# A change to a kernel

A Trainium2 kernel in raw Bass for eight cores. Each change is traced through the code before it is run; then its result is given, and at the end why.

## The inputs

From the reference program:

~~~python
D_MODEL = 1024
BATCH = 1
SEQ = 512
DEPTH = 1
CTX_LEN = 256
GRID_W = 64
A_HEADS = 8
A_DH = 64
A_DV = 2 * A_DH
A_WIDTH = A_HEADS * A_DV
H_HEADS = 8
H_DK = 128
H_DV = 128
H_WIDTH = H_HEADS * H_DV
CHUNK = 64
Q_BLOCK = 128
ROPE_BASE = 10000.0
EPS = 1e-6
IN_COLS = (
    ("attn_k", A_HEADS * 2 * A_DH),
    ("attn_v", A_WIDTH),
    ("hgrn_i", H_WIDTH),
    ("hgrn_f_fwd", H_HEADS * H_DK),
    ("hgrn_f_bwd", H_HEADS * H_DK),
    ("attn_q", A_HEADS * 2 * A_DH),
    ("hgrn_q", H_HEADS * H_DK),
    ("attn_z", A_WIDTH),
    ("hgrn_z", H_WIDTH),
    ("merge_gate", 2 * D_MODEL),
)
IN_WIDTH = (4 * A_HEADS * A_DH + A_WIDTH + H_WIDTH + 3 * H_HEADS * H_DK
            + A_WIDTH + H_WIDTH + 2 * D_MODEL)
kernel_name = "hybrid_diffattn_hgrn2_dit_layer"
_drawn_inputs = setup_inputs
def setup_inputs(seed: int = 0) -> dict:
    key = jax.random.key(seed)
    ks = jax.random.split(key, 24)
    D = D_MODEL
    def nrm(k, shape, s):
        return jax.random.normal(k, shape, jnp.float32) * s
    return {
        "x": nrm(ks[0], (BATCH, SEQ, D), 1.0),
        "c": nrm(ks[1], (BATCH, D), 1.0),
        "ctx": nrm(ks[2], (BATCH, CTX_LEN, D), 1.0),
        "c_ctx": nrm(ks[3], (D,), 1.0),
        "w_mod": nrm(ks[4], (DEPTH, D, 3 * D), D ** -0.5),
        "b_mod": nrm(ks[5], (DEPTH, 3 * D), 0.02),
        "norm_gain": 1.0 + nrm(ks[6], (DEPTH, D), 0.02),
        "w_in": nrm(ks[7], (DEPTH, D, IN_WIDTH), D ** -0.5),
        "q_norm_gain": 1.0 + nrm(ks[8], (DEPTH, A_DH), 0.02),
        "k_norm_gain": 1.0 + nrm(ks[9], (DEPTH, A_DH), 0.02),
        "lambda_q1": nrm(ks[10], (DEPTH, A_DH), 0.1),
        "lambda_k1": nrm(ks[11], (DEPTH, A_DH), 0.1),
        "lambda_q2": nrm(ks[12], (DEPTH, A_DH), 0.1),
        "lambda_k2": nrm(ks[13], (DEPTH, A_DH), 0.1),
        "subln_gain": 1.0 + nrm(ks[14], (DEPTH, A_DV), 0.02),
        "hgrn_lb_fwd": nrm(ks[15], (DEPTH + 1, H_HEADS * H_DK), 0.5),
        "hgrn_lb_bwd": nrm(ks[16], (DEPTH + 1, H_HEADS * H_DK), 0.5),
        "hgrn_norm_gain": 1.0 + nrm(ks[17], (DEPTH, H_DV), 0.02),
        "w_br_attn": nrm(ks[18], (DEPTH, A_WIDTH, D), A_WIDTH ** -0.5),
        "w_br_hgrn": nrm(ks[19], (DEPTH, H_WIDTH, D), H_WIDTH ** -0.5),
        "w_out": nrm(ks[20], (DEPTH, D, D), D ** -0.5),
    }
def setup_inputs(seed=0):
    import zlib
    import numpy as np
    out = dict(_drawn_inputs(seed))
    spreads = {}
    factors = {'b_mod': 3.099,
     'norm_gain': 7.153,
     'q_norm_gain': 8.0,
     'k_norm_gain': 8.0,
     'lambda_q1': 8.0,
     'lambda_q2': 4.428,
     'subln_gain': 8.0,
     'hgrn_lb_fwd': 8.0,
     'hgrn_lb_bwd': 8.0,
     'hgrn_norm_gain': 8.0}
    for name, (base, spread) in spreads.items():
        noise = np.random.default_rng([zlib.crc32(name.encode()), seed]).standard_normal(out[name].shape)
        drawn = base * np.exp(spread * noise) if base else spread * noise
        out[name] = jnp.asarray(drawn.astype(out[name].dtype))
    for name, factor in factors.items():
        out[name] = (out[name] * factor).astype(out[name].dtype)
    return out
~~~

## The kernel

This version passes the check below. Parts that the changes do not touch are left out, as marked.

~~~python
from contextlib import ExitStack
import concourse.bass as bass
from concourse import mybir
F32 = mybir.dt.float32
F32R = mybir.dt.float32r
I32 = mybir.dt.int32
ALU = mybir.AluOpType
ACT = mybir.ActivationFunctionType
AX = mybir.AxisListType
CORES = 8
P = 128
D = 1024
KB = D // P
TC = 256
TL = 512
T = TL + TC
TOK = TL // CORES
NEAR = TL // 2 - TOK
FAR = TL // 2
TILES = T // P
HEADS = 8
DH = 64
HO = HEADS * TOK
LEVELS = 6
UC = 256
RING = 3
SLOTS = 3
# ... lines 28 to 30 left out
LAM_INIT = 0.8 - 0.6
COL = {"k": 0, "v": 1024, "i": 2048, "f": 3072, "b": 4096, "q": 5120, "hq": 6144, "zA": 7168, "zH": 8192,
# ... lines 33 to 44 stand in the diff
TAIL = units_of("v", "wbh", "wba", "wo")
OWN = MOD + units_of("hq", "q", "zH", "zA", "gA", "gH") + TAIL
FINISHED = ("hq", "q", "zH", "zA", "gA", "gH", "gv", "i", "wbh", "wba", "wo")
def first_steps():
    steps, waiting, own = [], [], iter(units_of("hq", "q", "zH", "zA", "gA", "gH"))
    def step(*what):
        steps.append(what)
        while waiting:
            steps.append(("join",) + waiting.pop())
    def product():
# ... lines 55 to 79 stand in the diff
            steps.append(("kT", i - 2))
        if 2 <= i < 2 + LEVELS + 1:
            step("intra", i - 2)
    product()
# ... lines 84 to 93 stand in the diff
        UNITS.append(("k", _s[1] // 3))
# ... lines 95 to 111 stand in the diff
    if m >= FIRST_TAIL:
        return m - FIRST_TAIL in (2, 6, 8, 13)
    return False
# ... lines 115 to 118 left out
        self.eng, self.sem, self.n = eng, sem, 0
# ... lines 120 to 123 left out
def hybrid_layer(nc, a, out):
    with ExitStack() as ctx:
        def sem(name):
            return ctx.enter_context(nc.semaphore(name))
# ... lines 128 to 136 left out
        small = place("small", [P, SMALL_COLS])
        masks = place("masks", [TOK, LEVELS + 1, TOK], I32)
        wraw = [place(f"wraw{i}", [P, KB, UC]) for i in range(RING)]
        prod = place("prod", [P, 2, UC])
        qbd = place("qbd", [P, HEADS, P])
        hq = place("hq", [P, HO])
        HOWN = top[0]
        hown = place("hown", [P, KB, 2, TOK], F32R)
# ... lines 145 to 155 left out
        ssx = place("ssx", [P, TILES])
# ... lines 157 to 166 left out
        hT = place("hT", [P, KB, 2, T], F32R)
# ... lines 168 to 177 left out
        wsplit = [place(f"wsplit{i}", [P, 2, KB, UC], F32R) for i in range(SLOTS)]
        wtail = [wsplit[0], wsplit_s, wsplit[1], wsplit_w, wsplit[2]]
# ... lines 180 to 193 left out
        htmp = place("htmp", [P, 4, T], offset=scans)
        kn = place("kn", [P, 2, 2 * UC])
        sqx = place("sqx", [P, D], offset=top[0] - 4096)
# ... lines 197 to 216 left out
        xt = place("xt", [P, TILES, D])
# ... lines 218 to 230 left out
        ident = c["ident"]
        cc = c["cc"].rearrange("p (k c) -> p k c", c=2)
        PS = ctx.enter_context(nc.psum_tensor("PS", [P, 8, 512], F32))
# ... lines 234 to 240 stand in the diff
        plain_used, gacc_ready = sem("plain_used"), sem("gacc_ready")
        prod_ready, prod_copied = sem("prod_ready"), sem("prod_copied")
        joined, own_free = sem("joined"), sem("own_free")
        dve_chain, act_chain, pool_chain = sem("dve_chain"), sem("act_chain"), sem("pool_chain")
# ... lines 245 to 251 stand in the diff
        silu_ready, kp_ready = sem("silu_ready"), sem("kp_ready")
        at_ready, at_copied = sem("at_ready"), sem("at_copied")
        qss_ready, qroot_ready, qu_ready = sem("qss_ready"), sem("qroot_ready"), sem("qu_ready")
        qrot_ready, qcos_ready, qbd_ready = sem("qrot_ready"), sem("qcos_ready"), sem("qbd_ready")
        mix_ready, mix_used, levels_ready, intra_used = (sem("mix_ready"), sem("mix_used"), sem("levels_ready"),
# ... lines 257 to 265 left out
        wT_ready, wTh_ready = sem("wT_ready"), sem("wTh_ready")
        wTl_ready, zsig_ready = sem("wTl_ready"), sem("zsig_ready")
        gv_ready, o_copied = sem("gv_ready"), sem("o_copied")
        oss_ready, oroot_ready = sem("oss_ready"), sem("oroot_ready")
        y_ready, yh_ready, yl_ready = sem("y_ready"), sem("yh_ready"), sem("yl_ready")
# ... lines 271 to 278 stand in the diff
                m, c0, w = a["w_mod"], 2 * D + u * UC, UC
            elif what in ("wbh", "wba", "wo"):
                m, c0, w = a[{"wbh": "w_br_hgrn", "wba": "w_br_attn", "wo": "w_out"}[what]], u * UC, UC
            else:
# ... lines 283 to 289 stand in the diff
            return UNITS.index(unit)
# ... lines 291 to 297 stand in the diff
        def split_wait(eng, m):
# ... lines 299 to 306 stand in the diff
            eng.wait_ge(joined, OWN.index((what, 3)) + 1)
# ... lines 308 to 319 stand in the diff
                        lo_wait(sp, SPLIT.index(before))
                    elif before in PLAIN:
                        sp.wait_ge(plain_used, PLAIN.index(before) + 1)
                    else:
                        sp.wait_ge(gacc_ready, UNITS[before][1] + 1)
                if RAW[n] >= RING and n >= len(MOD):
# ... lines 326 to 332 stand in the diff
                    sp.wait_ge(hk_ready, 2 * TILES)
                    sp.dma_start(xo[:], a["x_own"]).then_inc(xo_in, 16)
            for i, ks in enumerate((slice(0, 6), slice(6, KB))):
                sp.wait_ge(out_ready, i + 1)
# ... lines 337 to 341 left out
        def _(pe):
            mm = nc.tensor.matmul
            def mm3(dst, xh, xl, yh, yl, first, last):
                mm(dst, xh, yh, start=first, stop=False)
                mm(dst, xh, yl, start=False, stop=False)
                return mm(dst, xl, yh, start=False, stop=last)
# ... lines 348 to 353 stand in the diff
                dst = ps[3 + o % 2][:, 0:UC]
                for k in range(KB):
                    mm(dst, both(k), split_buffer(m)[:, 0, k, :], start=(k == 0), stop=False)
                    last = mm(dst, both(k), split_buffer(m)[:, 1, k, :], start=False, stop=(k == KB - 1))
                last.then_inc(prod_ready, 1)
            def mod_product(u):
                o = OWN.index(("mod", u))
                m = split_index("mod", u)
                lo_wait(pe, m)
                if o >= 2:
                    pe.wait_ge(prod_copied, o - 1)
                dst = ps[3 + o % 2][0:4, 0:UC]
                for k in range(KB):
                    cond = ccs[:, k, :, :].rearrange("p a c -> p (a c)")
                    mm(dst, cond, split_buffer(m)[:, 0, k, :], start=(k == 0), stop=False)
                    last = mm(dst, cond, split_buffer(m)[:, 1, k, :], start=False, stop=(k == KB - 1))
                last.then_inc(prod_ready, 1)
            def mod_join(u):
# ... lines 372 to 382 stand in the diff
                o = OWN.index((what, u))
                pe.wait_ge(prod_copied, o + 1)
                if what == "v":
                    for cb in range(2):
                        j = 2 * u + cb
                        for part in range(2):
                            last = mm(ps[6][:, j * TOK:(j + 1) * TOK],
                                      prod_v[:, o % 2, (2 * cb + part) * P:(2 * cb + part + 1) * P], c["sel"],
                                      start=(part == 0), stop=(part == 1))
                    last.then_inc(joined, 1)
# ... lines 393 to 398 stand in the diff
                for cb in range(2):
                    j = 2 * u + cb
# ... lines 401 to 416 left out
            def attention_values(u):
# ... lines 418 to 421 left out
                for cb in range(2):
                    dst = ps[3 + o % 2][:, cb * UC:(cb + 1) * UC].rearrange("p (a c) -> p a c", a=2)
                    for k in range(KB):
                        if u == 0 and cb == 0:
                            pe.wait_ge(sum_lower, k + 1)
# ... lines 427 to 457 stand in the diff
                    pe.wait_ge(at_copied, h)
# ... lines 459 to 469 left out
            def x_transposes(t):
                pe.wait_ge(diag_ready, t // 2 + 1)
                if t >= 2:
                    pe.wait_ge(xT_copied, t - 1)
                b = 5 * (t % 2)
                for k in range(KB):
# ... lines 476 to 492 stand in the diff
                if bk == 0:
                    lo_wait(pe, m)
# ... lines 495 to 517 left out
            def intra(st):
# ... lines 519 to 523 left out
                for h in range(HEADS):
                    t = slice(h * TOK, (h + 1) * TOK)
# ... lines 526 to 531 stand in the diff
                    gate_b_logits(*at)
# ... lines 533 to 648 left out
        def _(act):
            link = Chain(act, act_chain)
# ... lines 651 to 669 stand in the diff
                rows = slice(0, 4 if what == "mod" else P)
                act.wait_ge(prod_ready, o + 1)
                if o >= 2:
                    act.wait_ge(joined, o - 1)
                if what == "v":
                    dst, src = prod_v[:, o % 2, :], ps[3 + o % 2]
                else:
                    dst, src = prod[rows, o % 2, :], ps[3 + o % 2][rows, 0:UC]
# ... lines 678 to 688 stand in the diff
                  ACT.Copy).then_inc(xT_last, 1)
            def modulate(k):
                act.wait_ge(mod_final, k // 2 + 1)
                act.wait_ge(xT_copied, 4)
                act.wait_ge(xT_last, 2)
                if k >= 4:
                    h_wait(act, k - 4)
                src = xnT[:, k, 0, :]
# ... lines 697 to 721 stand in the diff
                s = h % 2
                if h >= 2:
                    act.wait_ge(at_ready, h - 1)
                act.wait_ge(f_ready, h + 1)
# ... lines 726 to 774 left out
            def kT_copy(i):
# ... lines 776 to 779 left out
                f(kT[:, 2 * j:2 * j + 2, bk * 2 * P:(bk + 1) * 2 * P],
                  ps[6].rearrange("p (h t) -> p h t", h=2), ACT.Copy).then_inc(kT_copied, 1)
# ... lines 782 to 794 stand in the diff
                elif what == "join" and at[1] == 3:
# ... lines 796 to 891 left out
        def _(dve):
            link = Chain(dve, dve_chain)
            v = nc.vector
            def bc(ap, shape):
# ... lines 896 to 909 stand in the diff
            v.memset(qbd[:], 0.0)
            v.memset(lamv[:], 1.0)
            dve.wait_ge(small_in, 16)
            lbs = c["lb"].rearrange("p (d l h) -> p d l h", d=2, l=2)
            v.tensor_tensor(lbd[:], lbs[:, :, 1, :], lbs[:, :, 0, :], ALU.subtract).then_inc(lb_ready, 1)
# ... lines 915 to 918 left out
            def weighted(dst, w, k):
                if k == 0:
                    return v.tensor_scalar(dst, w, cc[:, 0, 0:1], None, ALU.mult)
                return v.scalar_tensor_tensor(dst, w, cc[:, k, 0:1], dst, ALU.mult, ALU.add)
# ... lines 923 to 945 stand in the diff
                    last = v.tensor_scalar(rms_diag[:, t, :], ident, rrx[:, t:t + 1], None, ALU.mult)
                last.then_inc(diag_ready, 1)
            def xT_copy(t):
# ... lines 949 to 984 stand in the diff
            v.tensor_tensor(cosl, cosl, bc(g, [P, 4, DH]), ALU.mult)
# ... lines 986 to 988 left out
            v.tensor_scalar(gqs[:], c["gq"], DH ** -0.5, None, ALU.mult)
            v.tensor_scalar(gAs[:], c["gA"], 1.0 - LAM_INIT, None, ALU.mult)
# ... lines 991 to 1002 left out
                v.scalar_tensor_tensor(K[:, 0:NEAR], K[:, 0:NEAR], omf, c["mf"], ALU.mult, ALU.mult)
# ... lines 1004 to 1011 left out
            def decays_b(h):
                s, o = h % 2, slice(h * TOK, (h + 1) * TOK)
                dve.wait_ge(b_copied, h + 1)
                omb = om[:, 1, h:h + 1]
                K, F, C = kb[:, s, :], keep, cum
                v.tensor_scalar(gate_k[:, 1, o], gate_k[:, 1, o], omb, None, ALU.mult)
                v.scalar_tensor_tensor(K[:, 0:NEAR], K[:, 0:NEAR], omb, c["mb"], ALU.mult, ALU.mult)
                link(v.tensor_scalar(K[:, NEAR:], K[:, NEAR:], omb, None, ALU.mult))
                v.tensor_scalar(gate_f[:, 1, o], gate_k[:, 1, o], -1.0, 1.0, ALU.mult, ALU.add)
                link(v.tensor_scalar(F[:], K, -1.0, 1.0, ALU.mult, ALU.add))
                Ff, Fb = gate_f[:, 0, o], gate_f[:, 1, o][:, ::-1]
                v.tensor_tensor_scan(qcum[:, 0, :], Ff, Ff, 1.0, ALU.mult, ALU.min)
                v.tensor_tensor_scan(qcum[:, 1, ::-1], Fb, Fb, 1.0, ALU.mult, ALU.min)
                link(v.tensor_tensor_scan(C[:, 1:KB_N + 1], F[:], F[:], 1.0, ALU.mult, ALU.min))
                v.tensor_tensor(K, K, C[:, 0:KB_N], ALU.mult)
                if h == 0:
                    dve.wait_ge(silu_ready, 1)
                if h >= 2:
                    dve.wait_ge(at_ready, h - 1)
                v.tensor_tensor(qdec[:, s, :, :], qcum[:], bc(hq[:, o].unsqueeze(1), [P, 2, TOK]),
                                ALU.mult).then_inc(kp_ready, 1)
# ... lines 1033 to 1053 left out
            def key_norm(i):
# ... lines 1055 to 1064 left out
                    v.tensor_tensor(maps(kn[:, s, :]), maps(unit_k[:]), bc(c["gk"].unsqueeze(1), [P, 8, DH]),
                                    ALU.mult).then_inc(kn_ready, 1)
                    return
                for t in range(2):
# ... lines 1069 to 1075 left out
                    last = v.tensor_tensor(maps(cosp[:, at]), maps(unit_k[:, at]),
                                           bc(cosl[:, 2 * bk + t:2 * bk + t + 1, :], [P, 4, DH]), ALU.mult)
                link(last)
# ... lines 1079 to 1089 stand in the diff
                elif what == "join" and at[1] == 3:
                    if at[0] in ("hq", "zH", "zA"):
# ... lines 1092 to 1097 stand in the diff
                        key_norm(at[0] - 1)
                    if at[0] % 3 == 2:
# ... lines 1100 to 1110 left out
                elif what == "qrot":
                    dve.wait_ge(qrot_ready, 1)
                    link(v.tensor_tensor(by_head(qsin[:]), by_head(ps[5]), bc(c["sino"].unsqueeze(1), [P, HEADS, TOK]),
                                         ALU.mult))
                    dve.wait_ge(qcos_ready, 1)
                    for m in range(2):
                        r = slice(m * DH, (m + 1) * DH)
                        last = v.tensor_tensor(qbd[r, :, m * TOK:(m + 1) * TOK], by_head(qsin[r, :]),
# ... lines 1119 to 1135 left out
                v.tensor_scalar(cmat[:, h % 2, :], c["sel"], coef[:, h:h + 1], None, ALU.mult).then_inc(c_ready, 1)
# ... lines 1137 to 1164 left out
                    v.tensor_tensor(gatev[:], ps[7][:, 0:KB], c["bm"][:, 2 * KB:3 * KB], ALU.add).then_inc(own_free, 1)
# ... lines 1166 to 1198 left out
            v.tensor_tensor(mH[:], ps[7], zg["gH"][:], ALU.mult).then_inc(own_free, 1)
# ... lines 1200 to 1202 left out
            link(v.tensor_tensor(mT[:], ps[7], zg["gA"][:], ALU.mult))
# ... lines 1204 to 1217 left out
        def _(pool):
            link = Chain(pool, pool_chain)
# ... lines 1220 to 1223 left out
            def split_lo(m):
                n = SPLIT[m]
                pool.wait_ge(hi_ready, m + 1)
# ... lines 1227 to 1248 stand in the diff
                return (odd_tot if l % 2 else gate_f)[:, d, 0:HO >> l]
            def levels_start():
                pool.wait_ge(kp_ready, HEADS)
                link(g.tensor_tensor(mixK[:], gate_k[:, 0, :], gate_k[:, 1, :], ALU.add))
                pool.sem_inc(levels_ready, 1)
                for d in range(2):
                    last = g.tensor_tensor(gate_q[:, d, :], hq[:], gate_f[:, d, :], ALU.mult)
                link(last)
                pool.sem_inc(levels_ready, 1)
            def level_join(l):
# ... lines 1259 to 1261 left out
                for d in range(2):
# ... lines 1263 to 1268 left out
                    last = g.tensor_tensor(tot(l + 1, d), tt[:, :, 0], tt[:, :, 1], ALU.mult)
                link(last)
                pool.sem_inc(levels_ready, 1)
            def key_rsqrt(i):
                pool.wait_ge(ssn_ready, i + 1)
                if i >= 2:
# ... lines 1275 to 1291 stand in the diff
                                    c["coso"].unsqueeze(1).to_broadcast([P, HEADS, TOK]), ALU.mult
                                    ).then_inc(qcos_ready, 1)
# ... lines 1294 to 1301 left out
def core_order(r):
    import numpy as np
    turned = r >= CORES // 2
    q = CORES - 1 - r if turned else r
    first = q * TOK
    after = np.arange(first + TOK, TL // 2)
# ... lines 1308 to 1320 left out
def shape_constants():
# ... lines 1322 to 1329 left out
    pairs = (j[:, None] // DH == j[None, :] // DH).astype(np.float32)
    sel = (j[:, None] % TOK == i[None, :]).astype(np.float32)
    rot = np.zeros((P, P), np.float32)
# ... lines 1333 to 1335 left out
    return masks, np.eye(P, dtype=np.float32), pairs, sel, rot
def build_program():
    nc = bass.Bass("TRN2", target_bir_lowering=False)
    def dram(name, shape, dt=F32, kind="ExternalInput"):
        return nc.dram_tensor(name, shape, dt, kind=kind).ap()
# ... lines 1341 to 1347 stand in the diff
    return nc
def kernel(x, c, ctx, c_ctx, w_mod, b_mod, norm_gain, w_in, q_norm_gain, k_norm_gain, lambda_q1, lambda_k1, lambda_q2,
# ... lines 1350 to 1356 left out
    x, ctx, w_in = np.asarray(x)[0], np.asarray(ctx)[0], np.asarray(w_in)[0]
    masks, ident, pairs, sel, rot = shape_constants()
    cos, sin = rope_tables()
    sign = np.repeat(np.array([-1, 1, -1, 1], np.float32), DH // 4)
    wf, wb = w_in[:, COL["f"]:COL["f"] + D], w_in[:, COL["b"]:COL["b"] + D]
    lbf = np.stack([columns(v) for v in np.asarray(hgrn_lb_fwd)], 1)
    lbb = np.stack([columns(v) for v in np.asarray(hgrn_lb_bwd)], 1)
    weights = {"w_mod": np.ascontiguousarray(np.asarray(w_mod)[0]), "w_in": np.ascontiguousarray(w_in),
               "w_br_attn": np.ascontiguousarray(np.asarray(w_br_attn)[0]),
               "w_br_hgrn": np.ascontiguousarray(np.asarray(w_br_hgrn)[0]),
# ... lines 1367 to 1372 stand in the diff
        orders.append(order[:TOK])
        xr = x[order]
        def by_tile(t):
            return t[order].reshape(4, P, DH).transpose(1, 0, 2).reshape(P, -1)
        parts = {"cc": np.stack([columns(np.asarray(c)[0]), columns(c_ctx)], 2).reshape(P, -1),
# ... lines 1378 to 1380 left out
                 "gq": np.tile(np.asarray(q_norm_gain).reshape(DH, 1), (2, 1)), "gk": rows(k_norm_gain),
                 "ident": ident, "pairs": pairs, "sel": sel, "rot": rot, "cosl": by_tile(cos),
                 "sinl": by_tile(sin * sign), "coso": np.tile(cos[order[:TOK]].T, (2, 1)),
                 "sino": np.tile(sin[order[:TOK]].T, (2, 1)),
                 "parts": np.arange(P)[:, None] % 2 == np.arange(2)[None, :],
                 "mf": rows(ahead), "mb": rows(1 - ahead)}
        small = np.ascontiguousarray(np.concatenate([parts[n] for n in SMALL], 1).astype(np.float32))
        tokens = np.concatenate([xr, ctx[::-1] if turned else ctx])
# ... lines 1389 to 1396 stand in the diff
    for r in range(CORES):
        y[0, orders[r]] = res.results[r]["y_own"].transpose(1, 0, 2).reshape(D, TOK).T
    return y
~~~

## The check

Each version is built for the chip and then run in the instruction-level simulator with its race detector on. The run must end, and the outputs must be finite and agree with the reference within bounds. A version can fail by a data race, a semaphore race, a deadlock, NaN or inf, wrong values, a read of memory that it has not written, or a refusal by the build. The simulator fills memory that was never written with NaN and refuses most reads of bytes that still belong to an earlier tile.

## Change 1, to the kernel above

~~~diff
--- before.py
+++ after.py
@@ -33,12 +33,13 @@
        "gA": 9216, "gH": 10240}
 SMALL = {}
 _at = 0
-for _n, _w in (("cc", 2 * KB), ("bm", 3 * KB), ("ng", KB), ("lb", 4 * HEADS), ("gH", 1), ("gA", 1), ("gq", 1),
-               ("gk", DH), ("ident", P), ("sel", TOK), ("cosl", 4 * DH), ("sinl", 4 * DH),
-               ("coso", TOK), ("sino", TOK), ("parts", 2), ("pairs", P), ("rot", P), ("mf", NEAR), ("mb", NEAR)):
+for _n, _w in (("cc", 2 * KB), ("bm", 3 * KB), ("ng", KB), ("lb", 4 * HEADS), ("parts", 2), ("ident", P),
+               ("gH", 1), ("gA", 1), ("gq", 1), ("gk", DH), ("sel", TOK), ("cosl", 4 * DH), ("sinl", 4 * DH),
+               ("coso", TOK), ("sino", TOK), ("pairs", P), ("rot", P), ("mf", NEAR), ("mb", NEAR)):
     SMALL[_n] = slice(_at, _at + _w)
     _at += _w
 SMALL_COLS = _at
+SMALL_FIRST = SMALL["gH"].start
 def units_of(*names):
     return [(m, u) for m in names for u in range(D // UC)]
 MOD = [("mod", u) for i in range(D // UC) for u in (i, D // UC + i)]
@@ -55,25 +56,27 @@
         what = next(own)
         step("own", *what)
         waiting.append(what)
-    for h in range(HEADS):
+    for h in range(2):
         step("f", h)
+        step("b", h)
+    for _ in range(4):
         product()
-        if h < 2:
+    for h in range(2, HEADS):
+        step("f", h)
+        step("scan", h - 2)
+        product()
+        if h < 5:
             product()
         step("b", h)
         product()
-        if h == 0:
-            product()
-        if h > 0:
-            step("scan", h - 1)
         if h == 4:
             step("qss")
         if h == 5:
             step("qrot")
     for i in range(KBLOCKS):
         step("k", i)
-        if i == 1:
-            step("scan", HEADS - 1)
+        if i < 2:
+            step("scan", HEADS - 2 + i)
         if i % 3 == 2:
             product()
         if i >= 2:
@@ -84,10 +87,10 @@
     steps.append(("join",) + waiting.pop())
     return steps
 STEPS = first_steps()
-UNITS = list(MOD)
+UNITS = MOD[:2] + [("fb", 0)] + MOD[2:]
 for _s in STEPS:
-    if _s[0] in ("f", "b"):
-        UNITS.append(_s)
+    if _s[0] == "b" and _s[1] > 0:
+        UNITS.append(("fb", _s[1]))
     elif _s[0] == "own":
         UNITS.append(_s[1:])
     elif _s[0] == "k" and _s[1] % 3 == 0:
@@ -95,17 +98,21 @@
 UNITS += units_of("gv", "i")
 UNITS += TAIL
 PLAIN = [n for n, (m, u) in enumerate(UNITS) if m == "i"]
-SPLIT = [n for n, (m, u) in enumerate(UNITS) if m in ("f", "b", "k") or (m, u) in OWN]
+SPLIT = [n for n, (m, u) in enumerate(UNITS) if m in ("fb", "k") or (m, u) in OWN]
 FIRST_TAIL = SPLIT.index(UNITS.index(TAIL[0]))
+BEGIN = len(MOD) + 1
 RAW = []
 for _n, _unit in enumerate(UNITS):
     _t = _n - (len(UNITS) - len(TAIL))
-    if _unit in MOD:
-        RAW.append((0, 1, 2, RING)[_n % 4])
+    if _n < BEGIN:
+        RAW.append((0, 1, 2, RING, 0, 1, 2, RING, 0)[_n])
     elif _t >= 0 and _t % 4 == 3:
         RAW.append(RING if _t == 3 else RING + 1)
     else:
         RAW.append((_n - len(MOD) - max(_t, 0) // 4) % RING)
+SLOT = [0, 1, 2, 0, 1, 0, 1, 0, 1] + [m % SLOTS for m in range(FIRST_TAIL - BEGIN)]
+SLOT_BEFORE = [max((p for p in range(m) if SLOT[p] == SLOT[m]), default=None) for m in range(FIRST_TAIL)]
+SLOT_NEXT = {p: m for m, p in enumerate(SLOT_BEFORE) if p is not None}
 BEFORE = [max((m for m in range(n) if RAW[m] == RAW[n]), default=None) for n in range(len(UNITS))]
 def lower_on_pool(m):
     what, u = UNITS[SPLIT[m]]
@@ -234,7 +241,7 @@
         ps = [PS[:, i, :] for i in range(8)]
         def two(i):
             return PS[:, i:i + 2, :].rearrange("p a b -> p (a b)")
-        small_in, masks_in, xo_in, lam_in = sem("small_in"), sem("masks_in"), sem("xo_in"), sem("lam_in")
+        small_in, tables_in, masks_in, xo_in, lam_in = sem("small_in"), sem("tables_in"), sem("masks_in"), sem("xo_in"), sem("lam_in")
         x_in = [sem(f"x_in{i}") for i in range(TILES // 2)]
         raw_in = [sem(f"raw_in{i}") for i in range(RING + 2)]
         hi_ready, lo_pool, lo_dve = sem("hi_ready"), sem("lo_pool"), sem("lo_dve")
@@ -245,7 +252,7 @@
         sig_c, sc_ready, mod_final = sem("sig_c"), sem("sc_ready"), sem("mod_final")
         ssx_ready, rrx_ready, diag_ready = sem("ssx_ready"), sem("rrx_ready"), sem("diag_ready")
         xT_ready, xT_copied, xT_last, h_ready = sem("xT_ready"), sem("xT_copied"), sem("xT_last"), sem("h_ready")
-        h_hi, h_even, h_odd = sem("h_hi"), sem("h_even"), sem("h_odd")
+        h_hi, h_lo, own_ready = sem("h_hi"), sem("h_lo"), sem("own_ready")
         lb_ready, om_ready = sem("lb_ready"), sem("om_ready")
         lam_ready, lame_ready = sem("lam_ready"), sem("lame_ready")
         f_ready, b_ready, f_copied, b_copied = sem("f_ready"), sem("b_ready"), sem("f_copied"), sem("b_copied")
@@ -271,8 +278,8 @@
         out_ready, out_done = sem("out_ready"), [sem("out_done0"), sem("out_done1")]
         def unit_source(n):
             what, u = UNITS[n]
-            if what in ("f", "b"):
-                m, c0, w = a["w_" + what], u * P, P
+            if what == "fb":
+                m, c0, w = a["w_fb"], u * UC, UC
             elif what == "mod":
                 m, c0, w = a["w_mod"], u * UC, UC
             elif what == "gv":
@@ -283,7 +290,7 @@
                 m, c0, w = a["w_in"], COL[what] + u * UC, UC
             return m[:, c0:c0 + w].rearrange("(k p) c -> p k c", p=P), w
         def h_wait(eng, k):
-            eng.wait_ge(h_odd if k % 2 else h_even, k // 2 + 1)
+            eng.wait_ge(h_lo, k + 1)
         def raw_wait(eng, n):
             eng.wait_ge(raw_in[RAW[n]], 16 * RAW[:n + 1].count(RAW[n]))
         def index(*unit):
@@ -291,7 +298,7 @@
         def split_index(*unit):
             return SPLIT.index(index(*unit))
         def split_buffer(m):
-            return wsplit[m % SLOTS] if m < FIRST_TAIL else wtail[(m - FIRST_TAIL) % len(wtail)]
+            return wsplit[SLOT[m]] if m < FIRST_TAIL else wtail[(m - FIRST_TAIL) % len(wtail)]
         def lo_wait(eng, m):
             pool = lower_on_pool(m)
             eng.wait_ge(lo_pool if pool else lo_dve, LOWER[pool].index(m) + 1)
@@ -299,8 +306,8 @@
             what, u = UNITS[SPLIT[m]]
             if what == "k":
                 eng.wait_ge(kblk_ready, 3 * u + 3)
-            elif what in ("f", "b"):
-                eng.wait_ge(f_ready if what == "f" else b_ready, u + 1)
+            elif what == "fb":
+                eng.wait_ge(b_ready, u + 1)
             else:
                 eng.wait_ge(prod_ready, OWN.index((what, u)) + 1)
         def own_wait(eng, what):
@@ -308,12 +315,14 @@
         block = ctx.enter_context(nc.Block())
         @block.sync
         def _(sp):
-            sp.dma_start(small[:], a["small"]).then_inc(small_in, 16)
-            for i in range(TILES // 2):
+            sp.dma_start(small[:, 0:SMALL_FIRST], a["small"][:, 0:SMALL_FIRST]).then_inc(small_in, 16)
+            def tokens_load(i):
                 sp.dma_start(xt[:, 2 * i:2 * i + 2, :],
                              a["tokens"][2 * i * P:(2 * i + 2) * P, :].rearrange("(t p) d -> p t d", p=P)
                              ).then_inc(x_in[i], 16)
             for n in range(len(UNITS)):
+                if n < TILES // 2:
+                    tokens_load(n)
                 before = BEFORE[n]
                 if before is not None:
                     if before in SPLIT:
@@ -326,7 +335,8 @@
                     sp.wait_ge(sum_ready, KB if RAW[n] == RING else 2 * KB)
                 src, w = unit_source(n)
                 sp.dma_start(wraw[RAW[n]][:, :, 0:w], src).then_inc(raw_in[RAW[n]], 16)
-                if UNITS[n] == ("f", 0):
+                if UNITS[n] == MOD[-1]:
+                    sp.dma_start(small[:, SMALL_FIRST:], a["small"][:, SMALL_FIRST:]).then_inc(tables_in, 16)
                     sp.dma_start(masks[:], a["masks"]).then_inc(masks_in, 16)
                     sp.dma_start(lamq[:], a["lam"].rearrange("p (i d) -> p i d", d=DH)).then_inc(lam_in, 16)
                 if UNITS[n] == ("v", 0):
@@ -348,6 +358,8 @@
             def product(what, u, both):
                 o = OWN.index((what, u))
                 m = split_index(what, u)
+                if (what, u) == ("hq", 0):
+                    pe.wait_ge(own_ready, 1)
                 lo_wait(pe, m)
                 if o >= 2:
                     pe.wait_ge(prod_copied, o - 1)
@@ -372,11 +384,9 @@
                 o = OWN.index(("mod", u))
                 pair = o // 2
                 pe.wait_ge(prod_copied, o + 1)
-                if pair >= 2:
-                    pe.wait_ge(mod_final, pair - 1)
                 for cb in range(2):
-                    j = 2 * (2 * (o % 2) + cb)
-                    last = mm(ps[2 if pair % 2 else 7][:, j:j + 2], prod[0:4, o % 2, cb * P:(cb + 1) * P],
+                    j = 8 * pair + 2 * (2 * (o % 2) + cb)
+                    last = mm(ps[7][:, j:j + 2], prod[0:4, o % 2, cb * P:(cb + 1) * P],
                               c["parts"][0:4, :], start=True, stop=True)
                 last.then_inc(joined, 1)
             def join(what, u):
@@ -393,6 +403,7 @@
                     return
                 if (what, u) == ("hq", 0):
                     pe.wait_ge(mod_final, 4)
+                    pe.wait_ge(tables_in, 16)
                 elif u == 0:
                     pe.wait_ge(own_free, FINISHED.index(what))
                 dst = ps[6 if (what, u) == ("wo", 3) else 7]
@@ -427,31 +438,39 @@
                         last = mm(dst, sumA[k][:, 2 * u + cb, :, :].rearrange("p a t -> p (a t)"),
                                   split_buffer(m)[:, :, k, cb * P:(cb + 1) * P], start=(k == 0), stop=(k == KB - 1))
                 last.then_inc(prod_ready, 1)
+            def gate_f_block(h, k):
+                def toks(part):
+                    return hT[:, k, part, :].rearrange("p (a b) -> p a b", b=TC)[:, 0::2, :]
+                w = split_buffer(split_index("fb", h))
+                return mm3(ps[0].rearrange("p (a b) -> p a b", b=TC), w[:, 0, k, 0:P], w[:, 1, k, 0:P],
+                           toks(0), toks(1), k == 0, k == KB - 1)
+            def gate_b_block(h, k, bank, t):
+                w = split_buffer(split_index("fb", h))
+                return mm3(PS[:, bank, 0:t.stop - t.start], w[:, 0, k, P:UC], w[:, 1, k, P:UC],
+                           hT[:, k, 0, t], hT[:, k, 1, t], k == 0, k == KB - 1)
             def gate_f_logits(h):
-                m = split_index("f", h)
-                lo_wait(pe, m)
-                if h > 0:
-                    pe.wait_ge(f_copied, h)
-                def toks(k, part):
-                    return hT[:, k, part, :].rearrange("p (a b) -> p a b", b=TC)[:, 0::2, :]
-                w = split_buffer(m)
+                lo_wait(pe, split_index("fb", h))
+                pe.wait_ge(f_copied, h)
                 for k in range(KB):
-                    if h == 0:
-                        h_wait(pe, k)
-                    last = mm3(ps[0].rearrange("p (a b) -> p a b", b=TC), w[:, 0, k, 0:P], w[:, 1, k, 0:P],
-                               toks(k, 0), toks(k, 1), k == 0, k == KB - 1)
+                    last = gate_f_block(h, k)
                 last.then_inc(f_ready, 1)
             def gate_b_logits(h):
-                m = split_index("b", h)
-                lo_wait(pe, m)
-                if h > 0:
-                    pe.wait_ge(b_copied, h)
-                w = split_buffer(m)
+                pe.wait_ge(b_copied, h)
                 for bank, t in ((1, slice(0, TL)), (2, slice(TL, T))):
                     for k in range(KB):
-                        last = mm3(PS[:, bank, 0:t.stop - t.start], w[:, 0, k, 0:P], w[:, 1, k, 0:P],
-                                   hT[:, k, 0, t], hT[:, k, 1, t], k == 0, k == KB - 1)
+                        last = gate_b_block(h, k, bank, t)
                 last.then_inc(b_ready, 1)
+            def first_gates(k):
+                if k == 0:
+                    lo_wait(pe, split_index("fb", 0))
+                h_wait(pe, k)
+                last = gate_f_block(0, k)
+                if k == KB - 1:
+                    last.then_inc(f_ready, 1)
+                gate_b_block(0, k, 1, slice(0, TL))
+                last = gate_b_block(0, k, 2, slice(TL, T))
+                if k == KB - 1:
+                    last.then_inc(b_ready, 1)
             def scan_scores(h):
                 pe.wait_ge(kp_ready, h + 1)
                 if h > 0:
@@ -476,17 +495,36 @@
                     last = mm(two(b)[:, k * P:(k + 1) * P], xt[:, t, k * P:(k + 1) * P], rms_diag[:, t, :],
                               start=True, stop=True)
                 last.then_inc(xT_ready, 1)
-            for t in range(4):
-                x_transposes(t)
+            x_transposes(0)
+            x_transposes(1)
             pe.wait_ge(sc_ready, 1)
-            for o, (_, u) in enumerate(MOD):
-                mod_product(u)
-                if o == 0:
-                    x_transposes(4)
-                    x_transposes(5)
-                if o > 0:
-                    mod_join(MOD[o - 1][1])
-            mod_join(MOD[-1][1])
+            mod_product(MOD[0][1])
+            x_transposes(2)
+            x_transposes(3)
+            mod_product(MOD[1][1])
+            mod_join(MOD[0][1])
+            x_transposes(4)
+            x_transposes(5)
+            mod_join(MOD[1][1])
+            first_gates(0)
+            first_gates(1)
+            mod_product(MOD[2][1])
+            mod_product(MOD[3][1])
+            mod_join(MOD[2][1])
+            mod_join(MOD[3][1])
+            mod_product(MOD[4][1])
+            first_gates(2)
+            first_gates(3)
+            mod_product(MOD[5][1])
+            mod_join(MOD[4][1])
+            mod_join(MOD[5][1])
+            mod_product(MOD[6][1])
+            first_gates(4)
+            mod_product(MOD[7][1])
+            mod_join(MOD[6][1])
+            mod_join(MOD[7][1])
+            for k in range(5, KB):
+                first_gates(k)
             def key_block(i):
                 j, bk = divmod(i, 3)
                 m = split_index("k", j)
@@ -526,6 +564,8 @@
                     last = mm(ps[5][0:TOK, t], mixK[:, t], mixQ[:, t], start=True, stop=True)
                 last.then_inc(mix_used, 1)
             for what, *at in STEPS:
+                if what in ("f", "b") and at[0] == 0:
+                    continue
                 if what == "f":
                     gate_f_logits(*at)
                 elif what == "b":
@@ -651,19 +691,20 @@
             f = nc.scalar.activation
             def split_hi(m):
                 n = SPLIT[m]
-                w = P if UNITS[n][0] in ("f", "b") else UC
                 raw_wait(act, n)
                 j = m - FIRST_TAIL
                 if j == 1:
                     act.wait_ge(plain_used, len(PLAIN))
                 elif 0 <= j < len(wtail):
                     act.wait_ge(sum_ready, KB + {0: 3, 2: 6}.get(j, KB))
-                elif m >= SLOTS:
-                    split_wait(act, m - (SLOTS if m < FIRST_TAIL else len(wtail)))
-                f(split_buffer(m)[:, 0, :, 0:w], wraw[RAW[n]][:, :, 0:w], ACT.Copy).then_inc(hi_ready, 1)
+                elif m >= FIRST_TAIL:
+                    split_wait(act, m - len(wtail))
+                elif SLOT_BEFORE[m] is not None:
+                    split_wait(act, SLOT_BEFORE[m])
+                f(split_buffer(m)[:, 0, :, :], wraw[RAW[n]][:], ACT.Copy).then_inc(hi_ready, 1)
             def next_hi(*unit):
-                m = split_index(*unit) + SLOTS
-                if m < FIRST_TAIL:
+                m = SLOT_NEXT.get(split_index(*unit))
+                if m is not None:
                     split_hi(m)
             def prod_copy(what, u):
                 o = OWN.index((what, u))
@@ -678,11 +719,11 @@
                 f(dst, src, ACT.Copy).then_inc(prod_copied, 1)
             act.wait_ge(small_in, 16)
             f(modT[:, 0:KB, :], cc, ACT.Sigmoid).then_inc(sig_c, 1)
-            for t in range(TILES):
-                act.wait_ge(x_in[t // 2], 16)
-                link(f(sqx[:], xt[:, t, :], ACT.Square, accum_out=ssx[:, t:t + 1]))
-                if t % 2:
-                    act.sem_inc(ssx_ready, 1)
+            def squares(i):
+                act.wait_ge(x_in[i], 16)
+                for t in (2 * i, 2 * i + 1):
+                    link(f(sqx[:], xt[:, t, :], ACT.Square, accum_out=ssx[:, t:t + 1]))
+                act.sem_inc(ssx_ready, 1)
             def xT_copy(t):
                 act.wait_ge(xT_ready, t + 1)
                 f(xnT[:, :, 0, t * P:(t + 1) * P], two(5 * (t % 2)).rearrange("p (k t) -> p k t", k=KB),
@@ -697,25 +738,40 @@
                 f(htmp[:, k % 4, 0:TL], src[:, 0:TL], ACT.Identity, scale=modT[:, KB + k, 0:1], bias=modT[:, k, 0:1])
                 f(htmp[:, k % 4, TL:T], src[:, TL:T], ACT.Identity, scale=modT[:, KB + k, 1:2],
                   bias=modT[:, k, 1:2]).then_inc(h_ready, 1)
-            n_mod = len(MOD)
-            for m in range(n_mod):
-                split_hi(m)
-                if m == 3:
-                    xT_copy(4)
-                    xT_copy(5)
-                if m >= 2:
-                    prod_copy(*MOD[m - 2])
+            def mod_hi(o):
+                split_hi(split_index(*MOD[o]))
+            squares(0)
+            mod_hi(0)
+            squares(1)
+            mod_hi(1)
+            prod_copy(*MOD[0])
+            squares(2)
+            prod_copy(*MOD[1])
+            split_hi(split_index("fb", 0))
+            xT_copy(4)
+            xT_copy(5)
             modulate(0)
             modulate(1)
-            prod_copy(*MOD[-2])
+            mod_hi(2)
+            mod_hi(3)
+            prod_copy(*MOD[2])
+            mod_hi(4)
+            prod_copy(*MOD[3])
+            mod_hi(5)
             modulate(2)
-            prod_copy(*MOD[-1])
             modulate(3)
-            split_hi(n_mod)
-            for k in range(4, KB):
-                modulate(k)
-            for m in range(n_mod + 1, n_mod + SLOTS):
-                split_hi(m)
+            prod_copy(*MOD[4])
+            mod_hi(6)
+            prod_copy(*MOD[5])
+            mod_hi(7)
+            modulate(4)
+            prod_copy(*MOD[6])
+            modulate(5)
+            prod_copy(*MOD[7])
+            modulate(6)
+            modulate(7)
+            split_hi(BEGIN)
+            split_hi(BEGIN + 1)
             act.wait_ge(lb_ready, 1)
             f(om[:], lbd[:], ACT.Sigmoid).then_inc(om_ready, 1)
             def gate_copy_f(h):
@@ -782,13 +838,12 @@
             for what, *at in STEPS:
                 if what == "f":
                     gate_copy_f(*at)
-                    next_hi("f", *at)
                     if at[0] == 1:
                         act.wait_ge(lam_ready, 1)
                         f(lame[:], lame[:], ACT.Exp).then_inc(lame_ready, 1)
                 elif what == "b":
                     gate_copy_b(*at)
-                    next_hi("b", *at)
+                    next_hi("fb", *at)
                 elif what == "own":
                     prod_copy(*at)
                     next_hi(*at)
@@ -896,14 +951,13 @@
                 return ap.to_broadcast(shape)
             def split_lo(m):
                 n = SPLIT[m]
-                w = P if UNITS[n][0] in ("f", "b") else UC
                 dve.wait_ge(hi_ready, m + 1)
                 s = split_buffer(m)
-                v.tensor_tensor(s[:, 1, :, 0:w], wraw[RAW[n]][:, :, 0:w], s[:, 0, :, 0:w].bitcast(F32),
+                v.tensor_tensor(s[:, 1, :, :], wraw[RAW[n]][:], s[:, 0, :, :].bitcast(F32),
                                 ALU.subtract).then_inc(lo_dve, 1)
             def next_lo(*unit):
-                m = split_index(*unit) + SLOTS
-                if m < FIRST_TAIL and not lower_on_pool(m):
+                m = SLOT_NEXT.get(split_index(*unit))
+                if m is not None and not lower_on_pool(m):
                     split_lo(m)
             v.memset(epsv[:], EPS)
             v.memset(ones[:], 1.0)
@@ -923,23 +977,19 @@
             def mod_finish(i):
                 sh, sc = slice(2 * i, 2 * i + 2), slice(KB + 2 * i, KB + 2 * i + 2)
                 dve.wait_ge(joined, 2 * i + 2)
-                m = ps[2 if i % 2 else 7][:, 0:8].rearrange("p (j c) -> p j c", c=2)
+                m = ps[7][:, 8 * i:8 * i + 8].rearrange("p (j c) -> p j c", c=2)
                 v.tensor_tensor(modT[:, sh, :], m[:, 0:2, :], bc(c["bm"][:, sh].unsqueeze(2), [P, 2, 2]), ALU.add)
                 link(v.tensor_tensor(modT[:, sc, :], m[:, 2:4, :], bc(c["bm"][:, sc].unsqueeze(2), [P, 2, 2]),
                                      ALU.add))
                 link(v.tensor_scalar(modT[:, sc, :], modT[:, sc, :], 1.0, None, ALU.add))
                 v.tensor_tensor(modT[:, sc, :], modT[:, sc, :], bc(c["ng"][:, sh].unsqueeze(2), [P, 2, 2]),
                                 ALU.mult).then_inc(mod_final, 1)
-            def h_upper(k):
+            def h_parts(k):
                 dve.wait_ge(h_ready, k + 1)
-                v.tensor_copy(hown[:, k, 0, :], htmp[:, k % 4, 0:TOK])
                 v.tensor_copy(hT[:, k, 0, :], htmp[:, k % 4, :]).then_inc(h_hi, 1)
-            def h_lower_odd(k):
-                if k % 2:
-                    dve.wait_ge(h_hi, k + 1)
-                    v.tensor_tensor(hown[:, k, 1, :], htmp[:, k % 4, 0:TOK], hown[:, k, 0, :].bitcast(F32), ALU.subtract)
-                    v.tensor_tensor(hT[:, k, 1, :], htmp[:, k % 4, :], hT[:, k, 0, :].bitcast(F32),
-                                    ALU.subtract).then_inc(h_odd, 1)
+                dve.wait_ge(h_hi, k + 1)
+                v.tensor_tensor(hT[:, k, 1, :], htmp[:, k % 4, :], hT[:, k, 0, :].bitcast(F32),
+                                ALU.subtract).then_inc(h_lo, 1)
             def x_diag(i):
                 dve.wait_ge(rrx_ready, i + 1)
                 for t in (2 * i, 2 * i + 1):
@@ -949,36 +999,41 @@
                 dve.wait_ge(xT_ready, t + 1)
                 v.tensor_copy(xnT[:, :, 0, t * P:(t + 1) * P], two(5 * (t % 2)).rearrange("p (k t) -> p k t", k=KB)
                               ).then_inc(xT_copied, 1)
-            def h_parts(k):
-                h_upper(k)
-                h_lower_odd(k)
+            def mod_lo(o):
+                split_lo(split_index(*MOD[o]))
             x_diag(0)
-            x_diag(1)
+            mod_lo(0)
             xT_copy(0)
             xT_copy(1)
-            x_diag(2)
-            split_lo(0)
+            x_diag(1)
+            mod_lo(1)
             xT_copy(2)
             xT_copy(3)
-            for m in range(1, len(MOD)):
-                split_lo(m)
-                if m == 4:
-                    mod_finish(0)
-            mod_finish(1)
+            x_diag(2)
+            mod_finish(0)
+            split_lo(split_index("fb", 0))
             h_parts(0)
             h_parts(1)
+            mod_lo(2)
+            mod_lo(3)
+            mod_lo(4)
+            mod_finish(1)
+            mod_lo(5)
+            h_parts(2)
+            h_parts(3)
+            mod_lo(6)
             mod_finish(2)
-            h_parts(2)
+            mod_lo(7)
+            h_parts(4)
+            h_parts(5)
             mod_finish(3)
-            h_parts(3)
-            split_lo(len(MOD))
-            for k in range(4, KB):
-                h_parts(k)
-            dve.wait_ge(h_odd, KB // 2)
+            h_parts(6)
+            h_parts(7)
+            split_lo(BEGIN)
+            split_lo(BEGIN + 1)
+            h_wait(dve, KB - 1)
             v.memset(cum[:, 0:1], 1.0)
-            for m in range(len(MOD) + 1, len(MOD) + SLOTS):
-                if not lower_on_pool(m):
-                    split_lo(m)
+            dve.wait_ge(tables_in, 16)
             cosl = c["cosl"].rearrange("p (t d) -> p t d", d=DH)
             sinl = c["sinl"].rearrange("p (t d) -> p t d", d=DH)
             g = c["gk"].unsqueeze(1)
@@ -1079,11 +1134,10 @@
                 v.tensor_tensor(kn[:, s, :], cosp[:], rotp[:], ALU.add).then_inc(kn_ready, 1)
             for what, *at in STEPS:
                 if what == "f":
-                    next_lo("f", *at)
                     decays_f(*at)
                 elif what == "b":
-                    next_lo("b", *at)
-                    if at[0] > 0:
+                    next_lo("fb", *at)
+                    if at[0] > 1:
                         decays_b(*at)
                 elif what == "own":
                     next_lo(*at)
@@ -1092,6 +1146,7 @@
                         finish(at[0])
                     if at[0] == "hq":
                         decays_b(0)
+                        decays_b(1)
                 elif what == "k":
                     key_squares(*at)
                     if at[0] > 0:
@@ -1227,22 +1282,14 @@
                 s = split_buffer(m)
                 g.tensor_tensor(s[:, 1, :, :], wraw[RAW[n]][:], s[:, 0, :, :].bitcast(F32),
                                 ALU.subtract).then_inc(lo_pool, 1)
-            def next_lo(*unit):
-                m = split_index(*unit) + SLOTS
-                if m < FIRST_TAIL and lower_on_pool(m):
-                    split_lo(m)
             link(g.memset(mhalf[:], -0.5))
             for i in range(TILES // 2):
                 pool.wait_ge(ssx_ready, i + 1)
                 rsqrt(rrx[:, 2 * i:2 * i + 2], ssx[:, 2 * i:2 * i + 2], 1.0 / D, rrx_ready)
-            for k in range(0, KB, 2):
-                pool.wait_ge(h_hi, k + 1)
-                g.tensor_tensor(hown[:, k, 1, :], htmp[:, k % 4, 0:TOK], hown[:, k, 0, :].bitcast(F32), ALU.subtract)
-                g.tensor_tensor(hT[:, k, 1, :], htmp[:, k % 4, :], hT[:, k, 0, :].bitcast(F32),
-                                ALU.subtract).then_inc(h_even, 1)
-            for m in range(len(MOD), len(MOD) + SLOTS):
-                if lower_on_pool(m):
-                    split_lo(m)
+            for k in range(KB):
+                pool.wait_ge(h_lo, k + 1)
+                last = g.tensor_copy(hown[:, k, :, :], hT[:, k, :, 0:TOK])
+            last.then_inc(own_ready, 1)
             def halves(ap, l, which):
                 return ap.rearrange("p (n two b) -> p n two b", two=2, b=1 << l)[:, :, which, :]
             def tot(l, d):
@@ -1275,17 +1322,14 @@
                     pool.wait_ge(u_ready, i - 1)
                 rsqrt(rrn[:, i % 2, :], ssn[:, i % 2, :], 1.0 / DH, rrn_ready)
             for what, *at in STEPS:
-                if what in ("f", "b", "own"):
-                    next_lo(what, *at) if what != "own" else next_lo(*at)
-                elif what == "k":
+                if what == "k":
                     if at[0] == 0:
                         levels_start()
                     key_rsqrt(*at)
-                    if at[0] % 3 == 2:
-                        next_lo("k", at[0] // 3)
                 elif what == "intra" and at[0] < LEVELS - 1:
                     level_join(at[0])
                 elif what == "qss":
+                    pool.wait_ge(tables_in, 16)
                     pool.wait_ge(qu_ready, 1)
                     g.tensor_tensor(qcos[:].rearrange("p (h t) -> p h t", h=HEADS),
                                     qu[:].rearrange("p (h t) -> p h t", h=HEADS),
@@ -1341,7 +1385,7 @@
     a = {"small": dram("small", [P, SMALL_COLS]), "masks": dram("masks", [TOK, LEVELS + 1, TOK], I32),
          "lam": dram("lam", [P, 4 * DH]),
          "tokens": dram("tokens", [T, D]), "x_own": dram("x_own", [P, KB, TOK]), "w_mod": dram("w_mod", [D, 3 * D]),
-         "w_in": dram("w_in", [D, 11 * D]), "w_f": dram("w_f", [D, D]), "w_b": dram("w_b", [D, D]),
+         "w_in": dram("w_in", [D, 11 * D]), "w_fb": dram("w_fb", [D, 2 * D]),
          "w_br_attn": dram("w_br_attn", [D, D]), "w_br_hgrn": dram("w_br_hgrn", [D, D]), "w_out": dram("w_out", [D, D])}
     out = dram("y_own", [P, KB, TOK], kind="ExternalOutput")
     hybrid_layer(nc, a, out)
@@ -1367,6 +1411,9 @@
                "w_out": np.ascontiguousarray(np.asarray(w_out)[0])}
     lam = np.ascontiguousarray(rows(np.concatenate([np.asarray(v).reshape(-1) for v in
                                                     (lambda_q1, lambda_k1, lambda_q2, lambda_k2)])))
+    by_pair = [v.reshape(D, HEADS, 1, P) for v in (wf, wb)]
+    gates = {t: np.ascontiguousarray(np.concatenate(by_pair[::-1] if t else by_pair, 2).reshape(D, 2 * D))
+             for t in (False, True)}
     in_maps, orders = [], []
     for r in range(CORES):
         order, turned, ahead = core_order(r)
@@ -1389,8 +1436,7 @@
         x_own = np.ascontiguousarray(xr[:TOK].T.reshape(KB, P, TOK).transpose(1, 0, 2))
         in_maps.append({"small": small, "masks": masks, "lam": lam,
                         "tokens": np.ascontiguousarray(tokens), "x_own": x_own,
-                        "w_f": np.ascontiguousarray(wb if turned else wf),
-                        "w_b": np.ascontiguousarray(wf if turned else wb), **weights})
+                        "w_fb": gates[turned], **weights})
     nc = build_program()
     res = run_bass_kernel_spmd(nc, in_maps, core_ids=list(range(CORES)))
     y = np.empty((1, TL, D), np.float32)
~~~

### Trace

1. Hunks in order.
- SMALL reorder and SMALL_FIRST: column slices, the two-part load, new `tables_in`.
- `first_steps`: order of f, b, scan and own steps; four products after b 1.
- UNITS, SPLIT, RAW, SLOT, SLOT_BEFORE, SLOT_NEXT: units "fb", raw buffers, split slots.
- Semaphores: `h_even`/`h_odd` become `h_lo`; `own_ready` is new.
- `unit_source`, `split_wait`, the SP loop: `w_fb`, interleaved token loads, second small load.
- PE: `own_ready` and `tables_in` waits; `mod_join` all in bank 7; `first_gates` in banks 0, 1, 2; new opening order.
- ACT and DVE: full-width splits, new opening order, `decays_b(1)` moved to the hq join.
- Pool: lower parts removed, `hown` copied from `hT`.
- Host: `w_fb` built per core half.

2. SMALL. The early part holds cc, bm, ng, lb, parts, ident. `mod_join` reads `c["parts"]`, `x_diag` reads ident, `mod_finish` reads bm and ng, and the lb subtract reads lb; all are below SMALL_FIRST. Later columns: DVE and Pool have `wait_ge(tables_in, 16)` before cosl and coso, and PE waits in `join` for hq 0 before sel. These close.

3. Slots. MOD has 8 units and BEGIN is 9. Split indices: mod 0, mod 1, fb 0 = 2, mod 2 to 7 = 3 to 8, fb 1 = 9, hq0 = 10, hq1 = 11. SLOT begins 0,1,2,0,1,0,1,0,1, then 0,1,2. SLOT_NEXT[2] = 11, SLOT_NEXT[9] = 12, SLOT_NEXT[10] = 13. ACT issues hi for 0,1,2,3..8,9,10 and then 11 at step b 0, 12 at b 1, 13 at own hq0. This ascends, so `hi_ready` at m + 1 names the right split. DVE uses the same order for `lo_dve`. `lower_on_pool` returns False below FIRST_TAIL, so removing Pool's `next_lo` loses nothing.

4. Does bank 7 collide between PE joins and the DVE read in `mod_finish`? The removed wait was on `mod_final`. `mod_join(MOD[2])` follows `first_gates(0)`, which waits for `h_lo` 1. That comes from `h_parts(0)`, after `modulate(0)`, which waits for `mod_final` 1. `mod_join(MOD[4])` follows gates 2 and 3, and `modulate(2)` waits for `mod_final` 2. `mod_join(MOD[6])` follows gate 4, and `modulate(4)` waits for 3. Each earlier read is finished, so the collision the Trainium skill's PSUM page warns of is kept out.

5. Do `first_gates` overwrite banks 0 and 1 while x transposes are still being copied? `modulate` waits for `xT_copied` 4 and `xT_last` 2 before any `h_ready`, and the gates wait on `h_lo`. Banks 3 and 4 remain for the products. Three accumulation groups are open at once, but in three separate banks, so no start flag clears another group's bits.

6. Opening order. `modulate(2)` needs `mod_final` 2, hence joins 2 and 3 on PE. Those follow gates 0 and 1 and products 2 and 3, whose hi parts ACT issues before `modulate(2)`. `mod_lo(4)` on DVE before `mod_finish(1)` needs hi index 5, whose slot predecessor is index 3, product 2; PE reaches that without help. On ACT, `mod_hi(5)`, index 6, needs product 3, also reached. The later trips repeat this pattern. The opening closes.

7. `h_parts` and `hown`. The DVE lower part waits on `h_hi` k + 1 and then increments `h_lo`. Pool copies after `h_lo`, and PE waits for `own_ready` before hq 0. Eight products of two or three remain 24 in total: 4 + 15 + 4 + 1.

8. Now STEPS by hand. `step` appends its own entry first and only then flushes `waiting`. The start is f 0, b 0, f 1, b 1, own hq0, own hq1, join hq0, own hq2, join hq1, own hq3, join hq2. hq3 is left waiting. Then `step("f", 2)` gives f 2 followed by join hq3; then `step("scan", 0)`, and so on. So f 2 stands before both join hq3 and scan 0.

9. Does ACT pass step f 2? `gate_copy_f(2)` executes `if h >= 2: act.wait_ge(at_ready, h - 1)`, so it needs `at_ready` at 1. The line that increments `at_ready` is left out. Its pairing with `at_copied` in `scan_scores`, and the wait in `decays_b` that frees `qdec[:, s]`, place it at the end of a head's scan scores. `scan_scores(0)` begins with `pe.wait_ge(kp_ready, h + 1)`, so it needs `kp_ready` 1.

10. Who gives `kp_ready` 1? `decays_b(0)` ends with `.then_inc(kp_ready, 1)`. On DVE it is called in the branch `elif what == "join" and at[1] == 3:` for hq, which comes after f 2. At f 2 DVE calls `decays_f(2)`, whose head is not printed. By the mirror `dve.wait_ge(b_copied, h + 1)` it waits for `f_copied` 3, which comes from `gate_copy_f(2)` on ACT. The cycle is: ACT `gate_copy_f(2)` waits for scan 0, scan 0 for `decays_b(0)`, and `decays_b(0)` stands behind `decays_f(2)`, which waits for `gate_copy_f(2)`.

11. Could the cycle break if `decays_f(2)` had no such wait? `decays_b(0)` also holds `if h == 0: dve.wait_ge(silu_ready, 1)`. The hq activation belongs to ACT's own branch `elif what == "join" and at[1] == 3:`, again behind f 2 in ACT's stream. Its body is left out, but the joined hq values exist only after join hq3. PE places that join after f 2, while ACT is already held at `at_ready`. A second edge therefore closes the same loop. The ScalarE and VectorE queues are strict FIFO per the Trainium skill's PSUM page, so nothing overtakes the waits.

12. Did the old order satisfy the wait? In the old loop, h = 1 emitted f 1, then join hq3, b 1 and scan 0, all before f 2, so `at_ready` reached 1 in time. The new loop puts `step("scan", h - 2)` after `step("f", h)`. For h = 3 this alone would be harmless, since `decays_b(1)` is already issued at join hq3 and PE reaches scan 1 unaided. Only h = 2 has its producer behind the blocked step.

13. Remaining places. `w_fb` interleaves the two gate directions per head as [f | b], or [b | f] when turned, in columns of 256; it matches 0:P and P:UC. `split_wait` for fb uses `b_ready`, which follows `f_ready` in PE order.

14. Weighing: the opening, bank 7, slots and tables hold. The circular wait at f 2 among ACT, PE and DVE is met on every schedule, because each engine's stream is fixed by STEPS. The unseen parts are the `at_ready` increment and the heads of two helpers, but the printed pairings leave little room for another reading. The forecast is that the run stops after the hq products with ACT at `at_ready` and PE at `kp_ready`.

Verdict before the run: it deadlocks (chance of passing: 4 in 100).

### Result

The version deadlocked.

~~~text
DeadlockException: Deadlock detected!
simulate(): machine quiescent with 5 timeline(s) still parked — deadlock:
  Core 0: DVE waits for ACT, ACT waits for PE, PE waits for DVE.
  Core 0: DVE is stuck at I-4334 (EventSemaphore, just before kernel.py:1057): f_copied (Sem144) is 2 and must be >= 3. ACT I-3604 (Activation, kernel.py:783) would add 1, but comes 3 instructions after I-3601, where ACT is stuck; 5 more instructions would add to it.
  Core 0: ACT is stuck at I-3601 (EventSemaphore, just before kernel.py:782): at_ready (Sem148) is 0 and must be >= 1. PE I-797 (Matmult, kernel.py:487) would add 1, but comes 10 instructions after I-787, where PE is stuck; 7 more instructions would add to it.
  Core 0: PE is stuck at I-787 (EventSemaphore, just before kernel.py:486): kp_ready (Sem147) is 0 and must be >= 1. DVE I-4366 (TensorTensor, kernel.py:1086) would add 1, but comes 32 instructions after I-4334, where DVE is stuck; 7 more instructions would add to it.
  Core 0: PL is stuck at I-5050 (EventSemaphore, just before kernel.py:1334): qu_ready (Sem152) is 0 and must be >= 1. DVE I-4485 (TensorScalarPtr, kernel.py:1161) would add 1, but comes 151 instructions after I-4334, where DVE is stuck.
  Core 0: SP is stuck at I-184 (EventSemaphore, just before kernel.py:337): lo_dve (Sem115) is 17 and must be >= 18. DVE I-4382 (TensorTensor, kernel.py:956) would add 1, but comes 48 instructions after I-4334, where DVE is stuck; 38 more instructions would add to it.
~~~

## Trying a fix

Step 10 found it: DVE's `f_copied` 2 of 3, ACT's `at_ready` 0 of 1 and PE's `kp_ready` 0 of 1 form its cycle. The join of ("hq", 3) must precede f 2; moving ("q", 0) ahead flushes it without changing `UNITS`.

~~~diff
--- before.py
+++ after.py
@@ -60,5 +60,5 @@
         step("f", h)
         step("b", h)
-    for _ in range(4):
+    for _ in range(5):
         product()
     for h in range(2, HEADS):
@@ -66,5 +66,5 @@
         step("scan", h - 2)
         product()
-        if h < 5:
+        if 2 < h < 5:
             product()
         step("b", h)
~~~

The join of ("hq", 3) now precedes f 2, so `decays_b(0)` can raise `kp_ready` before DVE waits for `f_copied` 3. Products stay 5 + 14 + 4 + 1 = 24, and slot numbers stay put: fb 2 is split 16 and needs only split 13 finished. Later scans find `kp_ready` raised by earlier steps. The main risk is a hidden fault around k 0, which now precedes scan 6 and whose buffers are partly left out. A pass is more likely than not. Chance of passing: 73 in 100.

The patched version deadlocked.

~~~text
DeadlockException: Deadlock detected!
simulate(): machine quiescent with 5 timeline(s) still parked — deadlock:
  Core 0: ACT waits for PE, PE waits for ACT.
  Core 0: ACT is stuck at I-3795 (EventSemaphore, just before kernel.py:829): at_ready (Sem148) is 7 and must be >= 8. PE I-1728 (Matmult, kernel.py:487) would add 1, but comes 10 instructions after I-1718, where PE is stuck.
  Core 0: PE is stuck at I-1718 (EventSemaphore, just before kernel.py:486): at_copied (Sem149) is 6 and must be >= 7. ACT I-3800 (Activation, kernel.py:793) would add 1, but comes 5 instructions after I-3795, where ACT is stuck; 1 more instruction would add to it.
[cut]
~~~

### A second try, on top of the first

The run shows the first fault gone: `at_ready` climbed from 0 to 7, and another ring that it hid now shows. ACT's wait for `at_ready` 8, ahead of line 829, is just before `kT_copy`, so likely in the key copy. PE's wait for `at_copied` 7 opens scan 7. Since `at_copied` is 6, ACT has not reached the copy of scan 6; the diff places scan 6 after k 0, through `step("scan", HEADS - 2 + i)`. So ACT likely sits in k 0 waiting for scan 7, scan 7 waits for scan 6's copy, and that copy stands behind k 0. The kernel before the change issued scan 6 ahead of k 0, and scan 7 after k 1. The repair must put scan 6 back ahead of k 0. The message is cut after PE.

~~~diff
--- before.py
+++ after.py
@@ -74,8 +74,9 @@
         if h == 5:
             step("qrot")
+    step("scan", HEADS - 2)
     for i in range(KBLOCKS):
         step("k", i)
-        if i < 2:
-            step("scan", HEADS - 2 + i)
+        if i == 1:
+            step("scan", HEADS - 1)
         if i % 3 == 2:
             product()
~~~

Scan 6 needs `kp_ready` 7 from b 6 and `at_copied` 6 from scan 5, both earlier. ACT then copies it before k 0, so PE can finish scan 7 after k 1 and raise `at_ready` to 8. From b 7 onward the steps equal those of the passing kernel, and products and units keep their order. A race or wrong values from the new opening, the `hown` copy or the split slots could still show, but the key phase is proven order. Chance of passing: 83 in 100.

The patched version passed the check.

The pass confirms that both rings are gone; the patched version was not run on a chip. The patch cures the faults. It gives up the change's place for scan 6, behind k 0, and moves one product of head 2 ahead of f 2; `UNITS` stays the same. The second try guessed that ACT's wait sits in a left-out key copy; the pass fits that but does not show it. The first try alone deadlocked; the second was not run without the first.

## Why change 1 failed

PE, ACT, DVE and Pool each replay the one STEPS list in order, as the `for what, *at in STEPS:` loops show. No wait may depend, through other engines, on work behind it in its own engine's stream. Before the change, join hq3 and scan 0 both stood ahead of f 2. Only the join has to: PE reaches scan 0 from f 2 without ACT's later work.

The second ring breaks the same rule at the tail: a wait for the last scan may stand ahead of that scan's step only if the copies that scan needs are already in front of the wait. Scan 6 ahead of k 0 used to give that.

A chip would likely hang too, since the Trainium skill's page on debugging hangs lists unsatisfiable semaphore waits as a cause; it was not run.

The trace in hindsight. The verdict was right, and by the real cause of the first deadlock. Steps 8 to 10 decided it. The trace missed the second ring at the tail: it followed the waits at f 2 and left the move of scan 6 behind k 0 unexamined. The first try's forecast named that place as its risk.

One wording is false: step 7's "Eight products of two or three" should be six loop trips, h 2 to 7, giving 15; its sum of 24 holds.

Steps 9 and 10 rested on left-out lines, the `at_ready` increment and the head of `decays_f`; the first message bears out both. Step 11's `silu_ready` edge stays unreported, as DVE stops earlier. The patched version keeps that wait, but join hq3 now stands ahead of f 2. Step 6's opening is borne out by the engines reaching f 2, and by the pass.

To carry over. When a change reorders a step list that several engines replay, list the joins that the delayed flush leaves pending, and follow every cross-engine wait in each moved or following step, up to the end of the list, to its producer, and on through the waits in front of that producer, to check that the chain never comes back to work behind the first wait.
